# A change to a kernel

A Trainium2 kernel in raw Bass. Each change is traced through the code before it is run; then its result is given, and at the end why.

## The inputs

From the reference program:

~~~python
D_MODEL = 2048
BATCH = 1
SEQ = 512
DEPTH = 1
DEC_BATCH = 8
DEC_SEQ = 8
PAST_LEN = 1024
PAGE_SIZE = 128
N_HEADS = 8
HEAD_DIM = 64
V_DIM = 2 * HEAD_DIM
QK_COLS = N_HEADS * 2 * HEAD_DIM
ATTN_WIDTH = N_HEADS * V_DIM
Q_BLOCK = 128
SUBLN_EPS = 1e-5
MASK_VALUE = -1e30
POOL_WINDOWS = (2, 4, 8, 16)
N_POOL_GROUPS = len(POOL_WINDOWS)
POOL_WIDTH = D_MODEL // 2
POOL_GROUP_DIM = POOL_WIDTH // N_POOL_GROUPS
POOL_STATE = max(POOL_WINDOWS) - 1
N_BRANCHES = 2
GATE_COLS = N_BRANCHES * D_MODEL
IN_COLS = 2 * QK_COLS + ATTN_WIDTH + POOL_WIDTH + GATE_COLS
PEER_HEADS = 8
PEER_KEYS = 128
PEER_EXPERTS = PEER_KEYS * PEER_KEYS
PEER_HALF = 128
PEER_QDIM = 2 * PEER_HALF
PEER_TOPK = 16
PEER_BLOCK = 128
NORM_EPS = 1e-6
kernel_name = "diffattn_pool_peer_hybrid_step"
~~~

The reference program's inputs, by name, type and shape:

~~~text
x_prompt: float32 [1, 512, 2048]
x_sample: float32 [8, 8, 2048]
cache_k: float32 [1, 80, 128, 8, 2, 64]
cache_v: float32 [1, 80, 128, 8, 128]
state_pool: float32 [1, 8, 15, 1024]
page_table: int32 [8, 8]
norm1_g: float32 [1, 2048]
w_in: float32 [1, 2048, 8192]
b_gate: float32 [1, 4096]
lambda_q1: float32 [1, 64]
lambda_k1: float32 [1, 64]
lambda_q2: float32 [1, 64]
lambda_k2: float32 [1, 64]
subln_g: float32 [1, 128]
w_attn_branch: float32 [1, 1024, 2048]
pool_w: float32 [1, 4, 256, 256]
pool_scale: float32 [1, 1024]
w_pool_branch: float32 [1, 1024, 2048]
w_out: float32 [1, 2048, 2048]
norm2_g: float32 [1, 2048]
w_peer_q: float32 [1, 2048, 2048]
peer_sub_keys: float32 [1, 8, 2, 128, 128]
peer_u: float32 [1, 16384, 2048]
peer_v: float32 [1, 16384, 2048]
norm_f_g: float32 [2048]
~~~

## The kernel

This version passes the check below. Parts that the changes do not touch are left out, as marked.

~~~python
import math
import numpy as np
import concourse.bass as bass
from concourse import mybir
from contextlib import ExitStack
F = mybir.dt.float32
R = mybir.dt.float32r
I32 = mybir.dt.int32
U32 = mybir.dt.uint32
ALU = mybir.AluOpType
ACT = mybir.ActivationFunctionType
AX = mybir.AxisListType
P = 128
D = 2048
KD = D // P
SEQ, DB, DT = 512, 8, 8
NS = DB * DT
T = SEQ + NS
# ... lines 19 to 21 left out
PAGES = 8
POOLW, PSTATE = 1024, 15
WINDOWS = (2, 4, 8, 16)
PH, PK, TOPK = 8, 128, 16
# ... lines 26 to 31 left out
N_BR, N_OUT, N_PQ = 16, 16, 16
# ... lines 33 to 35 left out
G_U = G_PQ + N_PQ
N_W = G_U
N_U = PK
NTOK_G = 4
SEL_TILES = 6
G_FIRST = SEL_TILES * TB
TV = 384
N_SP = T - TV
# ... lines 44 to 60 stand in the diff
DOT_TILE = G_FIRST + 1
TU = 448
N_SU = T - TU
N_CELL = TU - TV
assert len(SUMS) == PK and SP_N * 4 == N_CELL
U_RING = 3
N_HALF = TV * 2 // GB
G_PER_HALF = GB // 2 // NTOK_G
G_TILES, D_TILES = 88, 93
def dots_of(n):
    n -= DOT_TILE
    return range(N_SU * n // D_TILES, N_SU * (n + 1) // D_TILES) if 0 <= n < D_TILES else ()
# ... lines 73 to 78 left out
H_EARLY = PK * GB // T
COLS = 4
# ... lines 81 to 83 left out
def quadrant(q):
    return slice(q * QR, (q + 1) * QR)
def tokens(tb):
    return P if tb < TB - 1 else NS
def hybrid_step(nc, x_prompt, x_sample, cache_k, cache_v, state_pool, page_table, norm1_g, w_in, b_gate,
                lambda_q1, lambda_k1, lambda_q2, lambda_k2, subln_g, w_attn_branch, pool_w, pool_scale,
                w_pool_branch, w_out, norm2_g, w_peer_q, peer_sub_keys, peer_u, peer_v, norm_f_g,
                y_prompt, y_sample, k_prompt, v_prompt, pool_prompt, k_sample, v_sample, pool_sample):
    ctx = ExitStack()
    with ctx:
        ctx.enter_context(nc.allow_non_contiguous_dma("columns of gains and biases"))
        BASE = (nc.sbuf_base + 63) // 64 * 64
# ... lines 96 to 98 left out
        A_CONST = A_RING + 6 * KD * P * 4
        A_X = A_CONST + 4352
        class Region:
            def __init__(self, at, end):
                self.at, self.end = BASE + at, BASE + end
            def __call__(self, name, shape, dt=F):
                size = int(np.prod(shape[1:])) * 4
                t = nc.alloc_sbuf_tensor_at(name, shape, dt, offset=self.at)
                self.at += (size + 31) // 32 * 32
                assert self.at <= self.end, (name, self.at - self.end)
                return t
        END = nc.sbuf_usable_end // 32 * 32 - BASE
# ... lines 111 to 118 left out
        r = Region(A_CONST, A_X)
# ... lines 120 to 135 left out
        page_rows = r("page_rows", [P, DB * PAGES], U32)
# ... lines 137 to 139 left out
        lam_c = r("lam_c", [P, 2])
        r = Region(A_X, END)
        r = Region(masks_at, iota_at)
        s_act = r("s_act", [P, PK])
# ... lines 144 to 150 stand in the diff
        rstd = r("rstd", [P, T])
        v_nat = r("v_nat", [P, TB, H * VD])
        pT = r("pT", [P, 8, T])
        k_stage = r("k_stage", [P, TB, P])
        r = Region(A_MAIN, A_RING)
        x_in = [r(f"x_in{tb}", [P, D]) for tb in range(4)]
        xt_out = [Region(A_MAIN + s * D * 4, A_RING)(f"xt_out{s}", [P, KD, P]) for s in range(2)]
        r = Region(A_X + 2 * T * 4, END)
        x_stat = r("x_stat", [P, 3 * TB + 1])
        r = Region(A_X + 3 * T * 4, END)
        g_row = r("g_row", [P, D])
        x_in.append(r("x_in4", [P, D]))
        lam_raw = r("lam_raw", [P, 5, HD])
        x_again = [Region(A_X + 3 * T * 4 + s * D * 4, END)(f"x_again{s}", [P, D]) for s in range(2)]
        x_junk = Region(A_X + 3 * T * 4 + TB * H * VD * 4, END)("x_junk", [P, D])
        SEG = PSTATE + DT
        EXL = PSTATE + SEQ + DB * SEG
        r = Region(A_X + 3 * T * 4, END)
# ... lines 169 to 173 left out
        assert r.at - BASE <= A_X + 3 * T * 4 + TB * H * VD * 4
        pool_rows = Region(st_at, END)("pool_rows", [NS, POOLW])
        A_ATT = A_X + 3 * T * 4 + TB * H * VD * 4
        r = Region(A_ATT, END)
# ... lines 178 to 181 left out
        r = Region(A_ATT, END)
# ... lines 183 to 188 left out
        K_RING = V_RING = 4
# ... lines 190 to 204 left out
        iaT = r("iaT", [P, T])
        ibT = r("ibT", [P, T])
# ... lines 207 to 209 left out
        si = r("si", [P, TB, 16, 16], U32)
# ... lines 211 to 213 left out
        s_ev = r("s_ev", [P, 2, TB, PK])
        r = Region(x2, END)
# ... lines 216 to 219 left out
        tp = r("tp", [P, PH, TOPK], U32)
        tpa = r("tpa", [P, 2, PH * TOPK], U32)
# ... lines 222 to 225 left out
        r = Region(x2, END)
        one_i = [r(f"one_i{s}", [P, NTOK_G, PK]) for s in range(2)]
        gate_j = [r(f"gate_j{s}", [P, NTOK_G, PK]) for s in range(2)]
        u_rows = [r(f"u_rows{i}", [P, D]) for i in range(U_RING)]
        assert r.at - BASE <= END - 4096
        gmat = [Region(A_MAIN + s * PK * GB * 2, A_RING)(f"gmat{s}", [P, PK, GB // 2]) for s in range(2)]
        turned = [Region(A_MAIN + PK * GB * 4, A_RING)("turned0", [P, KD // 2, P]), Region(END - 4096, END)("turned1", [P, KD // 2, P])]
        r = Region(A_ACT, A_MAIN)
        v_hi = [r(f"v_hi{s}", [P, D], R) for s in range(4)]
        v_lo = [r(f"v_lo{s}", [P, D], R) for s in range(4)]
        r = Region(A_RING, A_CONST)
        v_raw = [r(f"v_raw{s}", [P, D // 2]) for s in range(V_RAWS)]
        wx_hi = [r(f"wx_hi{s}", [P, TV], R) for s in range(8)]
# ... lines 239 to 259 stand in the diff
        r = Region(rows_at, END - 4096)
        first_hi = [r("first_hi0", [P, D], R)]
        first_lo[0] = r("first_lo0", [P, D], R)
        first_hi.append(r("first_hi1", [P, D], R))
        first_wx.append(Region(r.at - BASE + TV * 4, END)("first_wx1", [P, TV]))
        first_x.append([r(f"first_x1{j}", [P, TV], R) for j in range(2)])
        r = Region(back_at, END)
        nf_sq = [r(f"nf_sq{s}", [P, T]) for s in range(2)]
        nf_sum = r("nf_sum", [P, T])
        y_rows = Region(A_ACT, A_MAIN)("y_rows", [P, TB, D])
        pair = [ctx.enter_context(nc.psum_tensor(f"pair{i}", [P, 2, 512], F)) for i in range(2)]
# ... lines 271 to 281 left out
        gelu_dram = nc.dram_tensor("gelu_dram", [N_U, P, TU], F).ap()
        ck = cache_k.rearrange("l n s h c d -> (l n s) (h c d)")
        cv = cache_v.rearrange("l n s h e -> (l n s) (h e)")
        u_tiles = peer_u.rearrange("l (e c j) d -> (l c) e j d", c=QR, j=PK)
# ... lines 286 to 291 stand in the diff
        const_in = sem("const_in")
        pool_const = sem("pool_const")
        vec_const = sem("vec_const")
        lam_exp, lam_dots = sem("lam_exp"), sem("lam_dots")
# ... lines 296 to 313 left out
        kp_in = [sem(f"kp_in{s}") for s in range(K_RING)]
        vp_in = [sem(f"vp_in{s}") for s in range(V_RING)]
# ... lines 316 to 326 left out
        sk_tmm, sk_tev, q_evd, sc_mm, sc_ev, top_done = (
            sem(n) for n in ("sk_tmm", "sk_tev", "q_evd", "sc_mm", "sc_ev", "top_done"))
        gx_in, gx_exp, sel_done, sel_tmm, sel_tev = (
            sem(n) for n in ("gx_in", "gx_exp", "sel_done", "sel_tmm", "sel_tev"))
# ... lines 331 to 336 left out
        e_wval, e_mm, e_taken, e_turned, e_added = (sem(n) for n in ("e_wval", "e_mm", "e_taken", "e_turned", "e_added"))
# ... lines 338 to 346 left out
        def ring_source(g):
# ... lines 348 to 359 left out
            return [(w_peer_q[0, q * KD * QR:(q + 1) * KD * QR, g * P:(g + 1) * P].rearrange("(k r) c -> r k c", r=QR),
                     quadrant(q), ks) for q in range(NQ)]
        def raw_count(g):
            n = sum(1 if m < G_BR else 2 if m < G_OUT else 1 if m < G_PQ else NQ for m in range(g % 2, g + 1, 2))
            return 16 * n
        U_RAW = [raw_count(N_W - 2 + s) for s in range(2)]
# ... lines 366 to 374 stand in the diff
            return [SP_N * j + b for j in range(COLS)]
        def value_parts(n):
            return (first_hi[n], first_lo[n]) if n < 2 else (v_hi[(n - 2) % 4], v_lo[(n - 2) % 4])
        def weight_parts(n):
# ... lines 379 to 381 left out
        def bank(d):
            b = (0, 2, 3, 1)[d % 4]
            return pair[b // 2][:, b % 2, 0:TV]
        def page_of(n):
            bp, i = divmod(n, 2 * PAGES)
            half, i = divmod(i, PAGES)
            bb, g = divmod(i, PAGES // 2)
            return bp, bb, half * (PAGES // 2) + g
# ... lines 390 to 396 left out
        def wait_w_in_out(eng, t):
            if t in OUT_ACT:
                eng.wait_ge(out_act, OUT_ACT.index(t) + 1)
            else:
                eng.wait_ge(out_dve, OUT_DVE.index(t) + 1)
        def weight_views(i, bb):
            o = 2 * DT * bb
            if i < 4:
                half, s_ = divmod(i, 2)
                ps = pair[3][:, 0, :].rearrange("p (g j x) -> p g j x", j=COLS, x=QR)
                out = s_aT[:, bb, 4 * half:4 * half + 4, s_ * COLS * DT:(s_ + 1) * COLS * DT].rearrange("p g (j t) -> p g j t", t=DT)
# ... lines 408 to 421 left out
        def _(sp):
# ... lines 423 to 441 left out
            for q in range(NQ):
                sp.dma_start(g2p[quadrant(q), :], norm2_g[0, q * KD * QR:(q + 1) * KD * QR].rearrange("(k r) -> r k", r=QR)).then_inc(const_in, 16)
# ... lines 444 to 464 left out
            def store_gelu(n):
                sp.wait_ge(a_gelu, n + 1)
                sp.dma_start(gelu_dram[n], tmp[:, n % 2, 0:TU]).then_inc(a_out[n % 2], 16)
# ... lines 468 to 473 left out
            def store_gates(n):
                if n in PIECES:
                    m, piece = PIECES[n]
                    j, at = slice(piece * PK // 4, (piece + 1) * PK // 4), slice(piece * PK // 8, (piece + 1) * PK // 8)
# ... lines 478 to 489 left out
            def load_v(i):
                if i >= V_RAWS:
                    sp.wait_ge(v_lod, i - V_RAWS + 1)
                n, half = V_HALF[i]
                sp.dma_start(v_raw[i % V_RAWS][:, :], v_tiles[:, n, half * D // 2:(half + 1) * D // 2]).then_inc(v_in[i % V_RAWS], 16)
            def load_weights(k):
# ... lines 496 to 499 left out
                sp.dma_start(a_back[0][:, :], gelu_dram[2 * k][:, 0:TV]).then_inc(ag_in[0], 16)
                sp.dma_start(g_back[k % 2][:, :, :, :], gmat_dram[:, k]).then_inc(ag_in[0], 16)
                sp.dma_start(a_back[1][:, :], gelu_dram[2 * k + 1][:, 0:TV]).then_inc(ag_in[1], 16)
            for s in range(2):
                sp.wait_ge(gm_out[s], 64 * (TV // GB))
# ... lines 505 to 511 stand in the diff
            load_v(1)
            store_gelu(N_U - 3)
# ... lines 514 to 533 stand in the diff
                for n in V_GROUPS[g]:
                    if V_AT[n, 1] + V_RAWS < len(V_HALF):
                        load_v(V_AT[n, 1] + V_RAWS)
                if 3 + 2 * g < N_PAIR:
                    load_weights(3 + 2 * g)
                for n in V_GROUPS[g + 1] if g + 1 < N_VG else ():
                    if V_AT[n, 0] + V_RAWS < len(V_HALF):
                        load_v(V_AT[n, 0] + V_RAWS)
            for n in range(4):
                c = slice(n * D // 4, (n + 1) * D // 4)
# ... lines 544 to 548 left out
        def _(pool):
# ... lines 550 to 597 left out
            def gather(dst, cache, b, g_, s):
                n = b * PAGES + g_
                pool.indirect_dma_start(out=dst[:, :], out_offset=None, in_=cache,
                                        in_offset=bass.IndirectOffsetOnAxis(ap=page_rows[:, n:n + 1], axis=0)
# ... lines 602 to 646 left out
            for t in range(N_PQ):
# ... lines 648 to 650 left out
            def gather_u(i):
                pool.indirect_dma_start(out=u_rows[i % U_RING][:, :], out_offset=None, in_=u_rows_dram,
                                        in_offset=bass.IndirectOffsetOnAxis(ap=e_slot[:, i:i + 1], axis=0)
                                        ).then_inc(u_row_in[i % U_RING], 16)
            pool.wait_ge(top_done, N_PQ + 2)
            pool.wait_ge(sel_tev, 3 * TB)
            for i in range(U_RING):
                gather_u(i)
            for i in range(U_RING, N_SU):
                pool.wait_ge(dot_done, DOT + i - U_RING + 1)
                gather_u(i)
            def gather_cells(b):
                for t in batch_tokens(b):
# ... lines 664 to 678 stand in the diff
                    g.memset(e_w[b % 2][:, :, b - 2], 0.0).then_inc(e_wval, 1)
                else:
# ... lines 681 to 712 stand in the diff
        @block.scalar
        def _(act):
            a = nc.scalar
            act.dma_start(g_row[:, :], norm1_g.broadcast_to([P, D])).then_inc(g_in, 16)
            def spread(tb):
# ... lines 718 to 723 left out
                a.activation(x_stat[0:w, TB + tb:TB + tb + 1], x_stat[0:w, tb:tb + 1], ACT.Sqrt,
                             bias=x_stat[0:w, 3 * TB:], scale=1.0 / D).then_inc(n_sqrt["n1"], 1)
            def take_x(tb):
                w = tokens(tb)
                for i in range(2):
                    act.wait_ge(xt_mm, 2 * tb + i + 1)
                    a.copy(act_hi[:, 8 * i:8 * i + 8, tb * P:tb * P + w], turned_x(x_pair(tb, i), w)).then_inc(n_hi["n1"], 1)
            def split_hi(g):
# ... lines 732 to 734 left out
                a.copy(w_hi[g % 2][:, :, :], w_raw[g % 2][:, :, :]).then_inc(hi_done, 1)
# ... lines 736 to 749 left out
            def norm_hi(key, dst, c):
                act.wait_ge(n_val[key], c + 1)
                a.copy(act_hi[:, dst, :], tmp[:, c % 2, :]).then_inc(n_hi[key], 1)
            act.wait_ge(lam_dots, 1)
            a.activation(lam_v[:, 2:4], lam_v[:, 0:2], ACT.Exp).then_inc(lam_exp, 1)
            def take_rows(i):
# ... lines 756 to 765 left out
                a.copy(dst[:, 0:4, c:c + P], pair[2][:, 0, :].rearrange("p (b c) -> p b c", c=P)).then_inc(nat_ev, 1)
                a.copy(dst[0:NS, 4, c:c + P], pair[2][0:NS, 1, 0:P]).then_inc(nat_ev, 1)
# ... lines 768 to 772 left out
            def take_again(tb):
# ... lines 774 to 777 left out
                for i in range(2):
                    a.copy(xt_out[tb % 2][:, 8 * i:8 * i + 8, 0:w], turned_x(pair[2 + i], w)).then_inc(xr_ev, 1)
            for t in range(T_G):
# ... lines 781 to 789 left out
                if t == T_Q:
                    act.wait_ge(pool_t_mm, 1)
                    a.copy(stT[:, :, :], pair[2][:, :, :].rearrange("p a (k t) -> p (a k) t", t=P)[:, :, 0:DB * PSTATE]).then_inc(pool_t_ev, 1)
                    act.wait_ge(pool_t_mm, 2)
                    a.copy(pool_rows[0:PSTATE, :], pair[3][0:PSTATE, :, :].rearrange("p a c -> p (a c)")).then_inc(pool_t_ev, 1)
                if t == T_Q + 1:
                    act.wait_ge(pool_t_mm, 3)
                    act.wait_ge(pool_out, 32)
                    a.copy(pool_rows[0:NS, :], pair[2][0:NS, :, :].rearrange("p a c -> p (a c)")).then_inc(pool_t_ev, 1)
# ... lines 799 to 844 left out
            def take_page(n):
# ... lines 846 to 850 left out
                a.copy(kT_page[:, 0:4, :], pair[0][:, 0, :].rearrange("p (h k) -> p h k", k=P)).then_inc(sa_tev_a, 1)
            def take_page_scores(bp, half):
                act.wait_ge(sa_s, 2 * PAGES * bp + PAGES * (half + 1))
# ... lines 854 to 856 left out
                a.copy(sp_[:, :, half * n:(half + 1) * n], pair[2][:, :, :]).then_inc(sa_scp, 1)
# ... lines 858 to 862 left out
            def take_weights(bp, i):
# ... lines 864 to 869 left out
                for bb in range(2):
                    out, first, _ = weight_views(i, bb)
                    a.copy(out, first).then_inc(sa_cp, 1)
            gate_sigmoid(8)
            for i in range(SLOTS):
# ... lines 875 to 888 left out
                if i >= V_LAG + PAGES and (i - V_LAG) % PAGES == 0:
# ... lines 890 to 893 left out
                    a.copy(o_rows[:, :, :], pair[3][:, 1, 0:2 * P].rearrange("p (s e) -> p s e", e=P)).then_inc(sa_oev, 1)
# ... lines 895 to 903 left out
            for i in range(8):
                act.wait_ge(back_in[i % 4], 16 * (i // 4 + 1))
                a.copy(act_hi[:, 8 + i, :], back[:, i % 4, :]).then_inc(pl_hi, 1)
            for h in range(H):
                act.wait_ge(n_val["sub"], h + 1)
                a.copy(act_hi[:, h, :], main[:, h, :]).then_inc(n_hi["sub"], 1)
# ... lines 910 to 912 left out
            for k in range(KD):
                act.wait_ge(merged_sum, k + 1)
                a.copy(act_hi[:, k, :], main[:, k, :]).then_inc(mg_hi, 1)
            for m in range(N_OUT):
# ... lines 917 to 920 left out
                for q in range(NQ):
                    act.dma_start(main[quadrant(m // NQ), m % NQ * NQ + q, :], back[quadrant(q), 2 + m % 2, :]).then_inc(h_placed[m % 2], 16)
# ... lines 923 to 925 left out
            def take_scores(t):
                act.wait_ge(sc_mm, t + 1)
                if t >= 2:
                    act.wait_ge(top_done, t - 1)
                ps = pair[2 + t % 2]
                a.copy(s_ev[:, t % 2, 0:4, :], ps[:, 0, :].rearrange("p (b k) -> p b k", k=P)).then_inc(sc_ev, 1)
                a.copy(s_ev[0:NS, t % 2, 4, :], ps[0:NS, 1, 0:P]).then_inc(sc_ev, 1)
            for t in range(N_PQ):
# ... lines 934 to 939 left out
                a.copy(skT[:, t % 2, :], pair[2 + t % 2][:, 1, P:2 * P]).then_inc(sk_tev, 1)
# ... lines 941 to 943 left out
            def u_high(n, s, first=False):
                for i in range(2):
# ... lines 946 to 948 left out
                    a.copy(w_hi[s][:, 8 * i:8 * i + 8, :], turned[i][:, :, :]).then_inc(u_hi, 1)
            def gelu(n):
# ... lines 951 to 953 left out
                a.activation(tmp[:, n % 2, 0:TU], pair[0][:, n % 2, 0:TU], ACT.Gelu).then_inc(a_gelu, 1)
            def gate_exp(tb):
                w = tokens(tb)
                act.wait_ge(gx_in, SEL_AT[tb] + 1)
                a.activation(sel[0:w, 2, :], sel[0:w, 2, :], ACT.Exp).then_inc(gx_exp, 1)
            def take_selected(tb):
                w = tokens(tb)
                act.wait_ge(sel_tmm, SEL_AT[tb] + 1)
                for i, dst in enumerate((iaT, ibT, gT)):
                    a.copy(dst[:, tb * P:tb * P + w], pair[1][:, 0, i * P:i * P + w]).then_inc(sel_tev, 1)
            def take_h(r):
                act.wait_ge(h_mm, H_MM + r + 1)
                a.copy(quad[:, :, r * P:(r + 1) * P].rearrange("t q (k r) -> t k q r", r=QR),
                       pair[1][:, r % 2, :].rearrange("t (k q r) -> t k q r", q=NQ, r=QR)).then_inc(h_ev, 1)
            def take_gates(g):
                m, i = divmod(g, G_PER_HALF)
# ... lines 970 to 972 left out
                a.copy(gmat[m % 2][:, :, i * NTOK_G:(i + 1) * NTOK_G],
                       pair[1][:, g % 2, :].rearrange("p (t j) -> p j t", j=PK)).then_inc(gm_ev, 1)
            u_high(0, 0, True)
            for n in range(N_U - 1):
                u_high(n + 1, (n + 1) % 2, n == 0)
                q, i = divmod(n, SEL_TILES)
# ... lines 979 to 987 left out
            def value_high(i):
                n, half = V_HALF[i]
                g, c = V_GROUP[n], slice(half * D // 2, (half + 1) * D // 2)
                act.wait_ge(v_in[i % V_RAWS], 16 * (i // V_RAWS + 1) + V_IN)
                if g >= 2:
                    act.wait_ge(acc_ps, (g - 1) * KD + 8 * (half + 1))
                a.copy(value_parts(n)[0][:, c], v_raw[i % V_RAWS][:, :]).then_inc(v_hid, 1)
            def weight_high(n):
# ... lines 996 to 1004 stand in the diff
            for i in range(3):
                value_high(i)
            gelu(N_U - 1)
            a.activation(s_act[:, :], s_act[:, :], ACT.Gelu).then_inc(a_gelu, 1)
            for i in (3, 4, 5):
                value_high(i)
            weight_high(2)
            weight_high(3)
            for i in (6, 7):
                value_high(i)
            weight_high(4)
# ... lines 1016 to 1033 stand in the diff
            act.wait_ge(wx_val, N_U)
            for k in range(KD):
                act.wait_ge(acc_done, (N_VG - 1) * KD + k + 1)
                if k >= 2:
                    act.wait_ge(sq_summed, k - 1)
                a.activation(nf_sq[k % 2][:, :], main[:, k, :], ACT.Square).then_inc(sq_done["nf"], 1)
            root("nf", 1)
            for k in range(KD):
# ... lines 1042 to 1044 left out
                a.copy(y_rows[:, 0:4, c], ps[:, 0, :].rearrange("p (b c) -> p b c", c=P)).then_inc(yt_ev, 1)
                a.copy(y_rows[0:NS, 4, c], ps[0:NS, 1, 0:P]).then_inc(yt_ev, 1)
        @block.vector
        def _(dve):
            v = nc.vector
            count = [0]
            def link(*ops):
                for op in ops:
                    op.then_inc(chain, 1)
                count[0] += len(ops)
                dve.wait_ge(chain, count[0])
# ... lines 1056 to 1063 left out
            link(v.tensor_scalar(col_f[:, 8:9], col_f[:, 7:8], 0.5, 48.0, ALU.mult, ALU.add))
            link(v.tensor_add(col_f[:, 3:4], col_f[:, 1:2], col_f[:, 8:9]))
            link(v.tensor_scalar(mask_new[:, :], iota_f[:, 0:112], col_f[:, 3:4], None, ALU.is_gt))
            link(v.scalar_tensor_tensor(mask_new[:, :], iota_f[:, 0:112], col_f[:, 8:9], mask_new[:, :], ALU.is_lt, ALU.add))
# ... lines 1068 to 1078 left out
            def scale(tb):
                for i in range(2):
                    x, inv, gain = scaled_part(tb, i)
                    v.scalar_tensor_tensor(x, x, inv, gain, ALU.mult, ALU.mult).then_inc(x_scaled, 1)
# ... lines 1083 to 1102 left out
            v.tensor_scalar(page_rows[:, :], page_i[:, :], float(P), col_f[:, 0:1], ALU.mult, ALU.add).then_inc(vec_const, 1)
# ... lines 1104 to 1111 left out
            def variance(key, n, ps, width, eps):
                dve.wait_ge(sq_used[key], n)
                v.tensor_scalar(as_halves(rstd[:, :]), halves(ps), 1.0 / width, eps, ALU.mult, ALU.add).then_inc(n_var[key], 1)
# ... lines 1115 to 1117 left out
            def norm_value(key, src, gain, c):
                if c >= 2:
                    dve.wait_ge(n_lo[key], c - 1)
                v.scalar_tensor_tensor(tmp[:, c % 2, :], main[:, src, :], gain, rstd[:, :], ALU.mult, ALU.mult).then_inc(n_val[key], 1)
# ... lines 1122 to 1210 left out
            def weights(u):
# ... lines 1212 to 1219 left out
                v.scalar_tensor_tensor(pa_buf[u % 2][:, 0:nk], s[:, 1, 0:nk], st[:, 7:8], pa_buf[u % 2][:, 0:nk],
                                       ALU.mult, ALU.add).then_inc(pa_a, 1)
# ... lines 1222 to 1298 left out
            v.tensor_scalar(as_halves(rstd[0:H, :]), pair[0][0:H, :, 0:TH], 1.0 / VD, SUBLN_EPS,
                            ALU.mult, ALU.add).then_inc(n_var["sub"], 1)
            dve.wait_ge(n_sqrt["sub"], 1)
            v.reciprocal(rstd[0:H, :], rstd[0:H, :]).then_inc(n_var["sub"], 1)
            for h in range(H):
                dve.wait_ge(sub_all, h + 1)
                v.scalar_tensor_tensor(as_halves(main[:, h, :]), as_halves(main[:, h, :]), subgc8[:, :],
                                       halves(2 + h % 2), ALU.mult, ALU.mult).then_inc(n_val["sub"], 1)
# ... lines 1307 to 1351 left out
            def best(t):
# ... lines 1353 to 1362 left out
                op.then_inc(top_done, 1)
# ... lines 1364 to 1407 left out
            def sel_key(tb, w, c):
# ... lines 1409 to 1411 left out
                link(v.tensor_tensor(ohk, ohk, sih.unsqueeze(2).broadcast_to(full), ALU.mult))
                if c == 0 and SEL_AT[tb]:
                    dve.wait_ge(sel_tmm, SEL_AT[tb])
                link(v.tensor_reduce(out=sel[0:w, c, :], in_=oh[0:w], axis=AX.X, op=ALU.add))
# ... lines 1416 to 1418 left out
            def sel_gate_out(tb, w):
                sel2 = sel[0:w, 2, :].rearrange("p (h k) -> p h k", k=TOPK)
                dve.wait_ge(gx_exp, SEL_AT[tb] + 1)
                link(v.tensor_reduce(out=ssum[0:w, 0, :], in_=sel2, axis=AX.X, op=ALU.add))
                link(v.reciprocal(ssum[0:w, 1, :], ssum[0:w, 0, :]))
                v.tensor_tensor(sel2, sel2, ssum[0:w, 1, :].unsqueeze(2).broadcast_to([w, PH, TOPK]), ALU.mult).then_inc(sel_done, 1)
# ... lines 1425 to 1427 left out
                u_low(0, 0, i)
            def expert_slots(tb):
                rows = slice(P - NS, P) if tb == 3 else slice(0, NS)
                v.scalar_tensor_tensor(e_slot[rows, :], sel[rows, 0, :], float(P), sel[rows, 1, :],
# ... lines 1432 to 1440 stand in the diff
                    u_low(SEL_TILES * q + 1 + i // 2, (1 + i // 2) % 2, i % 2)
                if q == 0:
                    best(N_PQ - 2)
                low_half(0)
                if q == 0:
                    best(N_PQ - 1)
                    dve.wait_ge(top_done, N_PQ)
# ... lines 1448 to 1466 left out
                low_half(10)
                sel_key(tb, w, 1)
                sel_gate_in(tb, w)
                low_half(11)
# ... lines 1471 to 1478 stand in the diff
                if g >= 2:
                    dve.wait_ge(gm_mm, g - 1)
                at, full = slice(g * NTOK_G, (g + 1) * NTOK_G), [P, NTOK_G, PK]
                v.tensor_tensor(one_i[g % 2][:, :, :], iota_f[:, :].unsqueeze(1).broadcast_to(full),
                                iaT[:, at].unsqueeze(2).broadcast_to(full), ALU.is_equal)
                for n in range(NTOK_G):
                    t = g * NTOK_G + n
                    op = v.tensor_scalar(gate_j[g % 2][:, n, :], iota_f[:, :], ibT[:, t:t + 1], gT[:, t:t + 1], ALU.is_equal, ALU.mult)
                op.then_inc(oh_v, 1)
            def dot(i):
                if i == 0:
                    dve.wait_ge(h_ev, H_EV + 4)
                dve.wait_ge(u_row_in[i % U_RING], U_IN + 16 * (i // U_RING + 1))
                v.tensor_tensor_reduce(out=u_rows[i % U_RING][:, :], in0=quad[:, :, :].rearrange("p a c -> p (a c)"),
                                       in1=u_rows[i % U_RING][:, :], scale=1.0, scalar=0.0, op0=ALU.mult, op1=ALU.add,
                                       accum_out=s_act[:, i:i + 1]).then_inc(dot_done, 1)
            for n in range(G_FIRST, N_U - 1):
                for part in range(2):
                    u_low(n + 1, (n + 1) % 2, part, n + 1 == N_U - 1)
                for g in groups_of(n):
                    one_hots(g)
# ... lines 1500 to 1509 stand in the diff
                c = slice(half * D // 2, (half + 1) * D // 2)
                dve.wait_ge(v_hid, i + 1)
                hi, lo = value_parts(n)
                v.tensor_sub(lo[:, c], v_raw[i % V_RAWS][:, :], hi[:, c].bitcast(F)).then_inc(v_lod, 1)
            def weigh(n):
                dve.wait_ge(ag_in[n % 2], (32 - 16 * (n % 2)) * (n // 2 + 1))
                v.tensor_tensor(weighed(n)[:, :].rearrange("i (m t) -> i m t", m=N_HALF), a_back[n % 2][:, :].rearrange("i (m t) -> i m t", m=N_HALF),
                                g_back[n // 2 % 2][:, :, n % 2, :], ALU.mult).then_inc(wx_val, 1)
            def weight_low(n):
                dve.wait_ge(wx_hid, n + 1)
# ... lines 1520 to 1531 stand in the diff
                v.tensor_add(main[:, d, 0:TV], bank(d), main[:, d, 0:TV]).then_inc(acc_done, 1)
            def add_expert_sums():
                for i in range(2):
                    dve.wait_ge(e_turned, i + 1)
                    out = main[:, 8 * i:8 * i + 8, TV:TU].rearrange("p k (j c) -> p k j c", c=SP_N)
                    ps = turned_x(pair[2 + i], P).rearrange("p k (j c) -> p k j c", c=QR)[:, :, :, 0:SP_N]
                    for j in range(COLS):
                        op = v.tensor_add(out[:, :, j, :], ps[:, :, j, :], out[:, :, j, :])
                    op.then_inc(e_added, 1)
            def add_slot_sums():
                for i in range(2):
# ... lines 1543 to 1545 left out
                    v.tensor_add(main[:, ks, TU:T - NS], ps[:, :, NS:P], main[:, ks, TU:T - NS]).then_inc(e_added, 1)
            for m in range(2):
                weigh(m)
            for m in range(2):
                weight_low(m)
            value_low(0)
            value_low(1)
            dve.wait_ge(a_done, N_U)
            value_low(2)
            dve.wait_ge(hT_back, 16)
            for d in range(KD):
# ... lines 1557 to 1559 left out
                if d in (0, 2, 4, 8, 11):
                    value_low(3 + (0, 2, 4, 8, 11).index(d))
                if d in (6, 12):
                    for n in (2, 3) if d == 6 else (4, 5):
                        weigh(n)
# ... lines 1565 to 1567 left out
                if d == 10:
                    dve.wait_ge(a_gelu, N_U + 1)
                    link(v.tensor_tensor(s_act[:, :], s_act[:, :], s_gate[:, :], ALU.mult))
            for g in range(1, N_VG):
                after = V_GROUPS[g + 1] if g + 1 < N_VG else ()
                for d in range(KD):
                    if g < N_VG - 1 or d < 12:
                        take_sum(g, d)
                    if d in (0, 8):
                        for n in after[d // 4:d // 4 + 2]:
                            weigh(n)
# ... lines 1579 to 1592 stand in the diff
                        add_expert_sums()
                    if (g, d) == (N_VG - 1, 5):
                        add_slot_sums()
            dve.wait_ge(wx_hid, N_U)
            added = 0
            for d in list(range(12, KD)) + [None]:
                if d is not None:
                    take_sum(N_VG - 1, d)
# ... lines 1601 to 1609 left out
            variance("nf", 1, 0, D, NORM_EPS)
            inverse("nf", 1)
            for k in range(KD):
                if k >= 2:
                    dve.wait_ge(yt_mm, k - 1)
                v.scalar_tensor_tensor(tmp[:, k % 2, :], main[:, k, :], gfc[:, k:k + 1], rstd[:, :], ALU.mult, ALU.mult).then_inc(n_val["nf"], 1)
        @block.tensor
        def _(pe):
            m_ = nc.tensor.matmul
# ... lines 1619 to 1783 left out
            def page_T(n):
                pe.wait_ge(kp_in[n % K_RING], 16 * (n // K_RING + 1))
# ... lines 1786 to 1791 left out
            def page_scores(n):
                bp, bb, g = page_of(n)
                half, g = divmod(g, PAGES // 2)
# ... lines 1795 to 1814 left out
            def turn_weights(bp, i):
# ... lines 1816 to 1819 left out
                if i < 4:
                    half, s_ = divmod(i, 2)
# ... lines 1822 to 1828 left out
            def values(m):
                b, g = divmod(m, PAGES)
                bp, bb = divmod(b, 2)
                pe.wait_ge(vp_in[m % V_RING], 16 * (m // V_RING + 1))
# ... lines 1833 to 1958 left out
            def turn_h(r):
                if r >= 2:
                    pe.wait_ge(h_ev, H_EV + r - 1)
                for kk in range(4):
                    for half in range(2):
                        at = slice(T - NS * (half + 1), T - NS * half)
                        for x in (act_hi, act_lo):
                            op = m_(pair[1][half * NS:(half + 1) * NS, r % 2, kk * P:(kk + 1) * P], x[:, 4 * r + kk, at].bitcast(F), ident[:, :],
                                    start=(x is act_hi), stop=(x is act_lo), skip_group_check=True)
                op.then_inc(h_mm, 1)
            def turn_selected(tb):
                w = tokens(tb)
                q = SEL_AT[tb]
                pe.wait_ge(sel_done, q + 1)
                if q:
                    pe.wait_ge(sel_tev, 3 * q)
# ... lines 1975 to 1977 left out
            def gate_matrix(g):
# ... lines 1979 to 1981 left out
                else:
                    pe.wait_ge(sel_tev, 3 * TB)
                for n in range(NTOK_G):
                    op = m_(pair[1][:, g % 2, n * PK:(n + 1) * PK], one_i[g % 2][:, n, :],
                            gate_j[g % 2][:, n, :], start=True, stop=True)
                op.then_inc(gm_mm, 1)
            pe.wait_ge(sc_ev, 2 * N_PQ)
            pe.wait_ge(q_evd, N_PQ)
            for n in range(N_U):
                expert_tile(n)
                q, i = divmod(n, SEL_TILES)
                if 1 <= q <= TB and i == (1 if q < TB else 0):
                    turn_selected(SEL_ORDER[q - 1])
                if n < 4:
                    turn_h(n)
# ... lines 1997 to 2009 stand in the diff
                for i in range(2):
                    for c in range(8):
                        op = tr(pair[2 + i][:, c // 4, c % 4 * P:(c % 4 + 1) * P], rows[:, (8 * i + c) * P:(8 * i + c + 1) * P])
                    op.then_inc(e_turned, 1)
            def value_terms(d, n, terms, start, stop):
# ... lines 2015 to 2017 left out
                for t in terms:
                    w, x = ((hi, xh), (hi, xl), (lo, xh))[t]
                    op = m_(bank(d), w[:, c], x[:, :], start=(start and t == terms[0]), stop=(stop and t == terms[-1]))
# ... lines 2021 to 2032 left out
            for g, ns in enumerate(V_GROUPS):
                if g:
                    pe.wait_ge(v_lod, V_AT[ns[-1], 0] + 1)
                    pe.wait_ge(wx_lod, ns[-1] + 1)
                for d in range(0 if g else 4, KD):
                    if d == 8:
                        pe.wait_ge(v_lod, V_AT[ns[-1], 1] + 1)
                    if (g, d) in SP_STEP:
# ... lines 2041 to 2047 stand in the diff
                        turn_rows(s_sum)
                    pe.wait_ge(acc_done, g * KD + d - 3)
                    for n in ns:
                        op = value_terms(d, n, (0, 1, 2), n == ns[0], n == ns[-1])
                    op.then_inc(acc_ps, 1)
            pe.wait_ge(acc_done, N_VG * KD)
# ... lines 2054 to 2063 left out
_INS = ["x_prompt", "x_sample", "cache_k", "cache_v", "state_pool", "page_table", "norm1_g", "w_in", "b_gate",
        "lambda_q1", "lambda_k1", "lambda_q2", "lambda_k2", "subln_g", "w_attn_branch", "pool_w", "pool_scale",
        "w_pool_branch", "w_out", "norm2_g", "w_peer_q", "peer_sub_keys", "peer_u", "peer_v", "norm_f_g"]
_OUTS = [(1, SEQ, D), (DB, DT, D), (1, 1, SEQ, H, 2, HD), (1, 1, SEQ, H, VD), (1, 1, PSTATE, POOLW),
         (1, DB, DT, H, 2, HD), (1, DB, DT, H, VD), (1, DB, PSTATE, POOLW)]
def kernel(**inputs):
# ... lines 2070 to 2079 left out
    for i, shape in enumerate(_OUTS):
# ... lines 2081 to 2084 left out
~~~

## The check

Each version is built for the chip and then run in the instruction-level simulator with its race detector on. The run must end, and the outputs must be finite and agree with the reference within bounds. A version can fail by a data race, a semaphore race, a deadlock, NaN or inf, wrong values, a read of memory that it has not written, or a refusal by the build. The simulator fills memory that was never written with NaN and refuses most reads of bytes that still belong to an earlier tile.

## Change 1, to the kernel above

~~~diff
--- before.py
+++ after.py
@@ -44,17 +44,18 @@
 N_G = TV // NTOK_G
 GB = 64
 SP_N = 16
-SP_STEP = [divmod(2 * KD + 4 + 24 * b, KD) for b in range(SP_N)]
+SP_STEP = [divmod(2 * KD + 4 + 12 * q, KD) for q in range(2 * SP_N)]
 SP_LAST = SP_STEP[-1][0]
 V_GROUPS = [(0, 1)] + [tuple(range(n, min(n + 4, N_U))) for n in range(2, N_U, 4)]
 N_VG = len(V_GROUPS)
 V_GROUP = {n: g for g, ns in enumerate(V_GROUPS) for n in ns}
 V_HALF = [(0, 0), (0, 1), (1, 0), (1, 1)] + [(n, h) for ns in V_GROUPS[1:] for h in range(2) for n in ns]
 V_AT = {x: i for i, x in enumerate(V_HALF)}
-V_RAWS = 3
-SUMS = sorted([(g, d) for g in range(1, N_VG - 1) for d in (4, 7, 12, 15)] + [(g, 6) for g in (5, 12, 19, 26)])
+V_RAWS, S_RING = 5, 3
+SUMS = sorted([(g, d) for g in range(1, N_VG - 1) for d in (3, 7, 11, 15)] + [(g, 6) for g in (5, 12, 19, 26)])
 SUM_AT = {x: i for i, x in enumerate(SUMS)}
-ROWS_AT = {min(i for i, x in enumerate(SUMS) if x > SP_STEP[b]) + 2 + j: (b + 1, j) for b in range(SP_N - 1) for j in range(5)}
+LOW_AT = (1, 2, 4, 5)
+ROWS_AT = {min(i for i, x in enumerate(SUMS) if x > SP_STEP[q]) + S_RING + k: (q + 1, k) for q in range(2 * SP_N - 1) for k in range(3)}
 N_PAIR = N_U // 2
 SEL_ORDER = (3, 4, 0, 1, 2)
 SEL_AT = {tb: q for q, tb in enumerate(SEL_ORDER)}
@@ -144,7 +145,6 @@
         e_act = r("e_act", [P, N_CELL])
         e_slot = Region(iota_at + P * 4, A_X)("e_slot", [P, PK], U32)
         r = Region(pages_at, A_X)
-        e_row = r("e_row", [P, N_CELL], U32)
         s_gate = r("s_gate", [P, PK])
         r = Region(A_X, END)
         tmp = r("tmp", [P, 2, T])
@@ -239,21 +239,22 @@
         lo_at = r.at - BASE
         wx_lo = [r(f"wx_lo{s}", [P, TV], R) for s in range(8)]
         wx = [Region(lo_at + s * TV * 4, A_CONST)(f"wx{s}", [P, TV]) for s in range(8)]
-        e_row3 = r("e_rows3", [P, D])
         g_back = [None, r("g_back1", [P, N_HALF, 2, GB // 2])]
         e_w = [r(f"e_w{s}", [P, COLS, QR]) for s in range(2)]
         s_sum = Region(A_MAIN - D * 4, A_MAIN)("s_sum", [P, D])
         first_lo = [None, Region(A_MAIN - D * 4, A_MAIN)("first_lo1", [P, D], R)]
         r = Region(A_X, END)
-        e_rows = [r("e_rows0", [P, D])]
+        e_sums = Region(A_X, END)("e_sums", [P, D])
+        e_rows = [r(f"e_rows{s}", [P, D // 2]) for s in range(2)]
         back_at = r.at - BASE
         a_back = [r(f"a_back{s}", [P, TV]) for s in range(2)]
         g_back[0] = r("g_back0", [P, N_HALF, 2, GB // 2])
         e_gate = r("e_gate", [P, N_CELL])
         e_cell = r("e_cell", [P, N_CELL], U32)
+        e_row = r("e_row", [P, 2, N_CELL], U32)
         rows_at = r.at - BASE
-        e_rows += [r(f"e_rows{s}", [P, D]) for s in (1, 2)] + [e_row3]
-        s_rows = [r(f"s_rows{s}", [P, D]) for s in range(2)]
+        e_rows += [r(f"e_rows{s}", [P, D // 2]) for s in (2, 3)]
+        s_rows = [r(f"s_rows{s}", [P, D]) for s in range(S_RING)]
         r = Region(A_X + 2 * T * 4, back_at)
         first_x = [[r(f"first_x0{j}", [P, TV], R) for j in range(2)]]
         first_wx = [Region(A_X + 2 * T * 4 + TV * 4, back_at)("first_wx0", [P, TV])]
@@ -286,6 +287,7 @@
         gelu_cells = gelu_dram.rearrange("j i t -> (j i t)").unsqueeze(1)
         u_rows_dram = peer_u.rearrange("l e d -> (l e) d")
         v_rows = peer_v.rearrange("l e d -> (l e) d")
+        v_half_rows = peer_v.rearrange("l e (h d) -> (l e h) d", h=2)
         v_tiles = peer_v.rearrange("l (i j) d -> (l i) j d", j=PK)
         def sem(name):
             return ctx.enter_context(nc.semaphore(name))
@@ -366,9 +368,9 @@
         v_in, V_IN = x_loaded[0:V_RAWS], 32
         h_mm, H_MM, h_ev, H_EV = xr_mm, TB, xr_ev, 2 * TB
         dot_done, DOT = x_scaled, 2 * TB
-        u_row_in, e_in, s_in = kp_in[0:U_RING], vp_in, kp_in[2:4]
+        u_row_in, e_in, s_in = kp_in[0:U_RING], vp_in, kp_in[1:1 + S_RING]
         U_IN = 16 * DB * PAGES // K_RING
-        S_IN = (U_IN + 16 * len(range(2, N_SU, U_RING)), U_IN)
+        S_IN = [U_IN + 16 * len(range(j, N_SU, U_RING)) * (j < U_RING) for j in range(1, 1 + S_RING)]
         s_done, S_DONE = x_scaled, 2 * TB + N_SU
         CELLS_IN = [16 * (2 + 8 + (8 if s < 2 else 0)) for s in range(4)]
         def batch_tokens(b):
@@ -505,7 +507,7 @@
             for s in range(2):
                 sp.wait_ge(hT_saved[s], 16 * N_OUT // 2)
             sp.dma_start(main[:, 0:H_EARLY, :], hT_dram[0:H_EARLY].rearrange("k p t -> p k t")).then_inc(hT_back, 16)
-            sp.wait_ge(top_done, N_PQ + 4)
+            sp.wait_ge(top_done, N_PQ + 3)
             load_weights(0)
             sp.wait_ge(u_turn, 2 * N_U - 2)
             load_v(0)
@@ -514,20 +516,21 @@
             sp.wait_ge(u_turn, 2 * N_U)
             load_v(2)
             load_v(3)
-            load_v(4)
+            load_v(5)
+            load_v(6)
             store_gelu(N_U - 2)
             sp.wait_ge(u_lo, 2 * N_U)
             sp.dma_start(main[:, H_EARLY:KD, :], hT_dram[H_EARLY:KD].rearrange("k p t -> p k t")).then_inc(hT_back, 16)
             store_gelu(N_U - 1)
             sp.wait_ge(a_done, N_U)
+            load_v(4)
             load_weights(1)
-            for i in (5, 6, 7):
+            for i in (7, 8, 9, 10):
                 load_v(i)
             load_weights(2)
-            for i in (8, 9):
+            for i in (11, 12):
                 load_v(i)
             load_weights(3)
-            load_v(10)
             for g in range(1, N_VG):
                 if 2 + 2 * g < N_PAIR:
                     load_weights(2 + 2 * g)
@@ -664,15 +667,16 @@
                     pool.indirect_dma_start(out=e_act[:, t:t + 1], out_offset=None, in_=gelu_cells,
                                             in_offset=bass.IndirectOffsetOnAxis(ap=e_cell[:, t:t + 1], axis=0)
                                             ).then_inc(back_in[b % 4], 16)
-            def gather_row(b, j):
+            def gather_row(q, j):
+                b, half = divmod(q, 2)
                 t = batch_tokens(b)[j]
-                pool.indirect_dma_start(out=e_rows[j][:, :], out_offset=None, in_=v_rows,
-                                        in_offset=bass.IndirectOffsetOnAxis(ap=e_row[:, t:t + 1], axis=0)
+                pool.indirect_dma_start(out=e_rows[j][:, :], out_offset=None, in_=v_half_rows,
+                                        in_offset=bass.IndirectOffsetOnAxis(ap=e_row[:, half, t:t + 1], axis=0)
                                         ).then_inc(e_in[j], 16)
             def gather_slot(i):
-                pool.indirect_dma_start(out=s_rows[i % 2][:, :], out_offset=None, in_=v_rows,
+                pool.indirect_dma_start(out=s_rows[i % S_RING][:, :], out_offset=None, in_=v_rows,
                                         in_offset=bass.IndirectOffsetOnAxis(ap=e_slot[:, i:i + 1], axis=0)
-                                        ).then_inc(s_in[i % 2], 16)
+                                        ).then_inc(s_in[i % S_RING], 16)
             def weigh(b):
                 pool.wait_ge(back_in[b % 4], CELLS_IN[b % 4] + 16 * COLS * (b // 4 + 1))
                 if b >= 2:
@@ -681,32 +685,35 @@
                     g.memset(e_w[b % 2][:, :, :], 0.0).then_inc(e_wval, 1)
                     pool.wait_ge(e_wval, 2 * b + 1)
                 g.tensor_tensor(e_w[b % 2][:, :, b], e_act[:, b::SP_N], e_gate[:, b::SP_N], ALU.mult).then_inc(e_wval, 1)
-            pool.wait_ge(top_done, N_PQ + 4)
+            pool.wait_ge(top_done, N_PQ + 3)
             pool.wait_ge(acc_ps, KD)
             for s in range(2):
                 pool.wait_ge(a_out[s], 16 * N_U // 2)
-            for i in range(2):
+            for i in range(S_RING):
                 gather_slot(i)
-            gather_cells(0)
+            for b in range(2):
+                gather_cells(b)
             for j in range(COLS):
                 gather_row(0, j)
-            gather_cells(1)
             for b in range(2):
                 weigh(b)
-            for i in range(2, PK + 2):
+            for i in range(S_RING, PK + S_RING):
                 if i < PK:
-                    pool.wait_ge(s_done, S_DONE + i - 1)
+                    pool.wait_ge(s_done, S_DONE + i - S_RING + 1)
                     gather_slot(i)
                 if i in ROWS_AT:
-                    b, j = ROWS_AT[i]
-                    if j == 0:
-                        pool.wait_ge(e_mm, b)
-                    if j < COLS:
-                        gather_row(b, j)
-                    if j == 1 and b + 1 < SP_N:
-                        gather_cells(b + 1)
-                    if j == 4 and b + 1 < SP_N:
-                        weigh(b + 1)
+                    q, k = ROWS_AT[i]
+                    b = q // 2 + 1
+                    if k == 0:
+                        pool.wait_ge(e_mm, q)
+                    if k < 2:
+                        gather_row(q, 2 * k)
+                        gather_row(q, 2 * k + 1)
+                    elif 2 <= b < SP_N:
+                        if q % 2:
+                            gather_cells(b)
+                        elif b + 1 <= SP_N and b >= 2:
+                            weigh(b)
             pool.wait_ge(k_out, 32 * H)
             pool.wait_ge(v_out, 32)
             pool.wait_ge(pool_out, 16 * (2 + DB))
@@ -996,9 +1003,9 @@
                 act.wait_ge(wx_val, n + 1)
                 a.copy(weight_parts(n)[0][:, :], weighed(n)[:, :]).then_inc(wx_hid, 1)
             def take_expert_sums():
-                act.wait_ge(e_mm, SP_N)
+                act.wait_ge(e_mm, 2 * SP_N)
                 for i in range(2):
-                    a.copy(e_rows[0][:, i * D // 2:(i + 1) * D // 2], pair[2 + i][:, :, :].rearrange("p a c -> p (a c)")).then_inc(e_taken, 1)
+                    a.copy(e_sums[:, i * D // 2:(i + 1) * D // 2], pair[2 + i][:, :, :].rearrange("p a c -> p (a c)")).then_inc(e_taken, 1)
             act.wait_ge(dot_done, DOT + N_SU)
             weight_high(0)
             weight_high(1)
@@ -1016,18 +1023,13 @@
             weight_high(5)
             for g in range(1, N_VG):
                 after = V_GROUPS[g + 1] if g + 1 < N_VG else ()
-                for n in V_GROUPS[g][0:3]:
-                    value_high(V_AT[n, 1])
-                for n in after[0:2]:
-                    weight_high(n)
-                for n in V_GROUPS[g][3:4]:
-                    value_high(V_AT[n, 1])
-                for n in after[0:3]:
-                    value_high(V_AT[n, 0])
-                for n in after[2:4]:
-                    weight_high(n)
-                for n in after[3:4]:
-                    value_high(V_AT[n, 0])
+                for half, ns in ((1, V_GROUPS[g]), (0, after)):
+                    for n in ns[0:2]:
+                        value_high(V_AT[n, half])
+                    for n in after[0:2] if half else after[2:4]:
+                        weight_high(n)
+                    for n in ns[2:4]:
+                        value_high(V_AT[n, half])
                 if g == SP_LAST:
                     take_expert_sums()
             act.wait_ge(e_added, 4)
@@ -1432,9 +1434,6 @@
                                        ALU.mult, ALU.add).then_inc(top_done, 1)
                 dve.wait_ge(sel_done, SEL_AT[tb] + 1)
                 link(v.tensor_copy(s_gate[rows, :], sel[rows, 2, :]))
-            def expert_rows():
-                dve.wait_ge(sel_tev, 3 * (SEL_AT[3] + 1))
-                v.scalar_tensor_tensor(e_row[:, :], iaT[:, TV:TU], float(P), ibT[:, TV:TU], ALU.mult, ALU.add).then_inc(top_done, 1)
             for q, tb in enumerate(SEL_ORDER):
                 w = tokens(tb)
                 def low_half(i):
@@ -1471,8 +1470,6 @@
                 sel_gate_out(tb, w)
                 if q < 2:
                     expert_slots(tb)
-                elif q == 2:
-                    expert_rows()
             def one_hots(g):
                 if g == 0:
                     dve.wait_ge(sel_tev, 3 * TB)
@@ -1500,10 +1497,13 @@
                 for i in dots_of(n):
                     dot(i)
             dve.wait_ge(gm_mm, N_G)
-            cell, col = iaT[:, 0:N_CELL], iaT[:, N_CELL:2 * N_CELL]
+            cell, col, row = (iaT[:, i * N_CELL:(i + 1) * N_CELL] for i in range(3))
             link(v.scalar_tensor_tensor(cell, ibT[:, TV:TU], float(P), iaT[:, TV:TU], ALU.mult, ALU.add),
                  v.tensor_scalar_add(col, iota_f[:, 0:N_CELL], float(TV)),
+                 v.scalar_tensor_tensor(row, iaT[:, TV:TU], float(P), ibT[:, TV:TU], ALU.mult, ALU.add),
                  v.tensor_copy(e_gate[:, :], gT[:, TV:TU]))
+            for half in range(2):
+                link(v.tensor_scalar(e_row[:, half, :], row, 2.0, float(half), ALU.mult, ALU.add))
             v.scalar_tensor_tensor(e_cell[:, :], cell, float(TU), col, ALU.mult, ALU.add).then_inc(top_done, 1)
             def value_low(i):
                 n, half = V_HALF[i]
@@ -1520,12 +1520,12 @@
                 hi, lo = weight_parts(n)
                 v.tensor_sub(lo[:, :], weighed(n)[:, :], hi[:, :].bitcast(F)).then_inc(wx_lod, 1)
             def add_slot(i):
-                dve.wait_ge(s_in[i % 2], S_IN[i % 2] + 16 * (i // 2 + 1))
+                dve.wait_ge(s_in[i % S_RING], S_IN[i % S_RING] + 16 * (i // S_RING + 1))
                 if i == 0:
                     v.tensor_scalar(s_sum[:, :], s_rows[0][:, :], s_act[:, 0:1], None, ALU.mult).then_inc(s_done, 1)
                 else:
                     dve.wait_ge(s_done, S_DONE + i)
-                    v.scalar_tensor_tensor(s_sum[:, :], s_rows[i % 2][:, :], s_act[:, i:i + 1], s_sum[:, :],
+                    v.scalar_tensor_tensor(s_sum[:, :], s_rows[i % S_RING][:, :], s_act[:, i:i + 1], s_sum[:, :],
                                            ALU.mult, ALU.add).then_inc(s_done, 1)
             def take_sum(p, d):
                 dve.wait_ge(acc_ps, p * KD + d + 1)
@@ -1579,14 +1579,10 @@
                     if d in (6, 14):
                         for n in after[d // 8 * 2:d // 8 * 2 + 2]:
                             weight_low(n)
-                    if d in (1, 2, 3, 5):
-                        i = (1, 2, 3, 5).index(d)
-                        for n in V_GROUPS[g][i:i + 1]:
-                            value_low(V_AT[n, 1])
-                    if d in (9, 10, 11, 13):
-                        i = (9, 10, 11, 13).index(d)
-                        for n in after[i:i + 1]:
-                            value_low(V_AT[n, 0])
+                    if d % 8 in LOW_AT:
+                        i = LOW_AT.index(d % 8)
+                        for n in V_GROUPS[g][i:i + 1] if d < 8 else after[i:i + 1]:
+                            value_low(V_AT[n, 1 if d < 8 else 0])
                     if (g, d) in SUM_AT:
                         add_slot(SUM_AT[g, d])
                     if (g, d) == (SP_LAST + 1, 11):
@@ -1997,13 +1993,14 @@
             pe.wait_ge(a_gelu, N_U - 1)
             pe.wait_ge(gm_ev, N_G)
             pe.wait_ge(dot_done, DOT + N_SU)
-            def expert_sums(b):
+            def expert_sums(q):
+                b, half = divmod(q, 2)
                 pe.wait_ge(e_wval, b * 2 + 2)
                 for j in range(COLS):
-                    pe.wait_ge(e_in[j], 16 * (b + 1) + U_IN)
-                for c in range(4):
+                    pe.wait_ge(e_in[j], 16 * (q + 1) + U_IN)
+                for c in range(2):
                     for j in range(COLS):
-                        op = m_(pair[2 + c // 2][quadrant(j), c % 2, :], e_w[b % 2][:, j, :],
+                        op = m_(pair[2 + half][quadrant(j), c, :], e_w[b % 2][:, j, :],
                                 e_rows[j][:, c * 512:(c + 1) * 512], start=(b == 0), stop=True, skip_group_check=True)
                 op.then_inc(e_mm, 1)
             def turn_rows(rows):
@@ -2041,7 +2038,7 @@
                         expert_sums(SP_STEP.index((g, d)))
                     if (g, d) == (SP_LAST + 1, 8):
                         pe.wait_ge(e_taken, 2)
-                        turn_rows(e_rows[0])
+                        turn_rows(e_sums)
                     if (g, d) == (N_VG - 1, 2):
                         pe.wait_ge(e_added, 2)
                         pe.wait_ge(s_done, S_DONE + PK)
~~~

### Trace

1. The hunks, in order.
- Constants: `SP_STEP` gets 32 entries spaced 12; `V_RAWS` 5, `S_RING` 3; `SUMS`, `LOW_AT` and `ROWS_AT` are remade.
- SBUF: `e_row` moves and doubles; `e_rows` become four half-width buffers; `e_sums` overlays two of them; `s_rows` becomes three; `e_rows3` goes.
- DRAM: the view `v_half_rows`. Semaphores: `s_in = kp_in[1:4]`, `S_IN` per slot, `v_in = x_loaded[0:5]`.
- SP: `top_done` target 3; load order 0, 1, 2, 3, 5, 6, 4, 7 and on.
- Pool: `gather_row(q, j)`, a three-slot ring, and a new schedule for cells and `weigh`.
- ACT: `take_expert_sums` waits for 32; value/weight order is regrouped.
- DVE: `expert_rows` goes; `row` and `e_row` are made beside `e_cell`; `add_slot` and `value_low` places change.
- PE: `expert_sums(q)` does one half; `turn_rows(e_sums)`.

2. Constants. `V_GROUPS` has 33 groups. `SUMS` has 31*4 + 4 = 128 entries, matching the assert. `SP_STEP` is 36+12q: (2,4), (3,0), (3,12), (4,8), (5,4), ..., last 408 = (25,8), so `SP_LAST` is 25. Between two steps lie at least three sums, so the three keys per q in `ROWS_AT` do not collide. The last keys come from (24,12): first later sum (24,15), index 98, keys 101 to 103, inside `range(3, 131)`.

3. Ring space. From `A_RING` the room is 6*16*128*4 = 49152 bytes. New use: `v_raw` 20480, `wx_hi` 12288, `wx_lo` 12288, `g_back1` 3072, `e_w` 1024, in all 49152. It fits exactly. In the `A_X` region the old rows after `rows_at` took 16384+16384; the new take 8192+24576, the same. `e_rows` before `back_at` still take 8192, and only `e_row` adds 512. The limit there cannot be formed from the printed lines.

4. Does the five-slot `v_raw` stall? `load_v(5)` waits `v_lod` 1 and `load_v(6)` waits 2; `value_low(0)` and `value_low(1)` stand before DVE's `a_done` wait, so both are met. `load_v(4)` follows `a_done`, and ACT's `value_high(4)` comes after `gelu(N_U - 1)`. Loads 7 to 10 need `v_lod` 3 to 6, reached by d = 4 of the first DVE loop, before `weigh(4)` at d = 12 needs `load_weights(2)`. In the group loop, g = 1 loads 13 to 16 and then 17 to 20, continuing from 12. No gap. The bases of `x_loaded[3]` and `[4]` are set in left-out lines.

5. Slot ring. `S_IN` for `kp_in[1]` and `[2]` adds the `gather_u` counts; `kp_in[3]` gets factor 0, as `U_RING` is 3. Pool's wait `S_DONE + i - 2` means slot i-3 has been consumed. Correct.

6. `e_row`. `top_done` had two slot increments, `expert_rows` and `e_cell`; three remain, and every old target 4 became 3. `row` is `iaT[:, 128:192]`, free after `gm_mm` reaches `N_G`, and apart from `TV:TU`. `link` orders `row` before both `e_row` writes, and those before the `e_cell` increment. The indices 2*row+half match `v_half_rows`.

7. PE. `expert_sums(q)` writes `pair[2 + half]`, banks c = 0 and 1, with `start` for b == 0. Each half has its own banks, and each j its own quadrant. The Trainium skill states that `first_mm` clears per bank and quadrant, so one half does not disturb the other. It waits `e_in[j]` at 16*(q+1)+`U_IN`, so row sets must arrive in order of q.

8. Pool's batch schedule, by hand. Before the loop: `gather_cells(0)`, `gather_cells(1)`, rows for q = 0, `weigh(0)`, `weigh(1)`. In the loop, with `b = q // 2 + 1` at k = 2:
- q = 1: b = 1, `2 <= b` fails, nothing.
- q = 2: b = 2, q even, so `weigh(2)`.
- q = 3: b = 2, q odd, so `gather_cells(2)`.
- q = 4: `weigh(3)`; q = 5: `gather_cells(3)`.
So is each batch weighed before its cells are fetched? The pair with the same b is (2b-2, 2b-1), even first. Yes.

9. Does `weigh(2)` have another source? It begins with `pool.wait_ge(back_in[b % 4], CELLS_IN[b % 4] + 16 * COLS * (b // 4 + 1))`: `back_in[2]` must reach 160 + 64 = 224. The base of 160 is the earlier traffic that `CELLS_IN` counts. Batches 0 and 1 increment `back_in[0]` and `back_in[1]`. The only printed call that adds the missing 64 to `back_in[2]` is `gather_cells(2)`, four DMAs of 16, and it stands later in the same Pool stream. If the base were larger, the earlier version's wait would not have covered its gathers; nothing printed raises it.

10. Where Pool stops. Rows for q = 2 come from `SP_STEP[1]` = (3,0). The first later sum is (3,3), index 8, so the keys are 11, 12, 13. At i = 13 Pool issues `gather_slot(13)` and then enters `weigh(2)`, where it stays. The k = 0 wait `e_mm` at 2 was met, since PE ran steps (2,4) and (3,0).

11. What follows. Rows for q = 3 have keys from (3,15), index 11, so 14 and up: never issued. PE at `SP_STEP[3]` = (4,8) calls `expert_sums(3)`, whose wait on `e_in[j]` for 64+`U_IN` finds only 48+`U_IN`. PE stops; DVE then stops in `take_sum(4, 8)` for lack of `acc_ps`. ACT and SP run out behind them through `acc_ps` and `v_lod`. Nothing remaining can issue Pool's next instruction.

12. The other side of `weigh`: its memset of column b-2 needs PE done with `e_w[b % 2]`. At even q = 2b-2 the wait `e_mm` ≥ 2b-2 covers q up to 2b-3, both halves of batch b-2. That order closes, so the fault is only that the cells come one batch late.

13. ACT's copy into `e_sums` overwrites `e_rows[0]` and `[1]` only after `e_mm` 32, and `turn_rows` waits `e_taken`. This closes, though it would never be reached.

14. Weighing: the stop in steps 8 to 11 is certain on every schedule, since waiter and supplier are on one in-order stream. The unseen limits (the 512 bytes, the `x_loaded` bases) are only possible faults. The forecast is a hang, with Pool in `weigh(2)` and PE at group 4, d = 8.

Verdict before the run: it deadlocks (chance of passing: 3 in 100).

### Result

The version deadlocked.

~~~text
DeadlockException: Deadlock detected!
simulate(): machine quiescent with 17 timeline(s) still parked — deadlock:
  core 0 I-13959: parked on SemWait { wait: SyncWait { sync_type: semaphore, id: 248, ant_name: Some("acc_ps"), wait_mode: sem_ge_imm, wait_value: Some(73), wait_reg: None }, receive_overhead_ns: 7 }
  core 0 I-1760: parked on SemWait { wait: SyncWait { sync_type: semaphore, id: 245, ant_name: Some("wx_val"), wait_mode: sem_ge_imm, wait_value: Some(22), wait_reg: None }, receive_overhead_ns: 0 }
  core 0 I-38619: parked on SemWait { wait: SyncWait { sync_type: semaphore, id: 154, ant_name: Some("vp_in0"), wait_mode: sem_ge_imm, wait_value: Some(320), wait_reg: None }, receive_overhead_ns: 12 }
  core 0 I-3889: parked on SemWait { wait: SyncWait { sync_type: semaphore, id: 201, ant_name: Some("back_in2"), wait_mode: sem_ge_imm, wait_value: Some(224), wait_reg: None }, receive_overhead_ns: 35 }
[cut]
~~~

## Trying a fix

Steps 8 to 11 found this. `back_in2` at 224 is Pool in `weigh(2)` before `gather_cells(2)`; `vp_in0` at 320, 64 + `U_IN`, is PE in `expert_sums(3)`; `acc_ps` at 73 is DVE in `take_sum(4, 8)`. The cells must be fetched one odd q earlier.

~~~diff
--- before.py
+++ after.py
@@ -710,9 +710,9 @@
                         gather_row(q, 2 * k)
                         gather_row(q, 2 * k + 1)
-                    elif 2 <= b < SP_N:
-                        if q % 2:
-                            gather_cells(b)
-                        elif b + 1 <= SP_N and b >= 2:
-                            weigh(b)
+                    elif q % 2:
+                        if b + 1 < SP_N:
+                            gather_cells(b + 1)
+                    elif b < SP_N:
+                        weigh(b)
             pool.wait_ge(k_out, 32 * H)
             pool.wait_ge(v_out, 32)
~~~

Odd q from 1 to 27 now fetch batches 2 to 15, and even q from 2 to 28 weigh them, each after its cells and before PE needs it at q = 2b. The wait on `e_mm` for 2b-2 still guards `e_w`. The third key after a step needs a sum 11 places on, before the next step at 12, so no new cycle forms. What remains is the unrun tail, `e_sums` and the last slots, where a hidden fault could show. Chance of passing: 88 in 100.

The patched version passed the check.

The run bears out that fetching batch b before `weigh(b)` removes the stop; the patched version was not run on a chip. It cures the fault, adds no wait and gives up no part of the change. "needs a sum 11 places on" is the largest gap only: after (5,4) the third sum is (5,11), seven on. Fetching batch 2 before the loop and batch b + 1 at odd q from 3 would also serve.

## Why change 1 failed

The rule comes from the code: a wait whose missing count can come only from instructions later on the same in-order stream never ends. A chip would hang as well, by the same program order. The kernel before the change had `gather_cells(b + 1)` at j = 1 and `weigh(b + 1)` at j = 4, cells first.

The trace in hindsight. The forecast was right. Step 8 decided it, and steps 9 and 10 followed it to the parked Pool wait.

One detail of step 11 is false: ACT and SP do not run out through `acc_ps` and `v_lod`. `acc_ps` has reached 72, which is all that `value_high(36)` and `value_high(37)` ask, so ACT goes on to `weight_high(20)` and waits for `wx_val` 21. DVE runs `weigh(20)` and `weigh(21)` only after `take_sum(4, 8)`. The printed `wx_val` wait of 22 likely belongs to SP in `load_weights(11)`, whose own wait is in left-out lines. The rest of step 11 holds.

Step 9 leaned on the version before the change for the base of 160, because other increments of `back_in` are left out; the parked wait shows only that `back_in2` stayed below 224, and the patched version, in which these four gathers come before `weigh(2)`, ran past it. The patched version differs from the failing one only in the batch schedule and passed, so the check accepted the 512 bytes of `e_row` and the `x_loaded` bases that steps 3 and 4 left open.

To carry over. When a schedule on one queue is rearranged, list for each batch, the first after the prologue included, which step fetches and which waits for the fetch, and check that the fetch is issued first.
